# A change to a kernel

A Trainium2 kernel in raw Bass. Each change is traced through the code before it is run; then its result is given, and at the end why.

## The inputs

From the reference program:

~~~python
D_MODEL = 1024
BATCH = 1
SEQ = 256
DEPTH = 1
CHUNK = 64
CONV_K = 4
GDN_HEADS = D_MODEL // 128
GDN_DK = 128
GDN_DV = 128
GDN_QK = GDN_HEADS * GDN_DK
GDN_V = GDN_HEADS * GDN_DV
GDN_CONV_CH = 2 * GDN_QK + GDN_V
SSD_P = 64
SSD_HEADS = D_MODEL // SSD_P
SSD_G = 2
SSD_N = 128
SSD_INNER = SSD_HEADS * SSD_P
SSD_BC = SSD_G * SSD_N
SSD_CONV_CH = SSD_INNER + 2 * SSD_BC
MIX_WIDTH = GDN_V + SSD_INNER
IN_WIDTH = GDN_CONV_CH + GDN_V + 2 * GDN_HEADS + SSD_INNER + SSD_CONV_CH + SSD_HEADS
N_EXPERTS = 32
TOP_K = 4
D_FF = D_MODEL
SWIGLU_ALPHA = 1.702
SWIGLU_LIMIT = 7.0
EXPERT_BLOCK = 128
EPS = 1e-6
_first_inputs = first_inputs
_narrow_inputs = first_inputs
NSA_HEADS = 8
NSA_KV_GROUPS = 2
NSA_HEADS_PER_GROUP = NSA_HEADS // NSA_KV_GROUPS
NSA_HEAD_DIM = 64
CMP_BLOCK = 32
CMP_STRIDE = 16
CMP_RATIO = CMP_BLOCK // CMP_STRIDE
CMP_HIDDEN = 256
SLC_BLOCK = 64
SLC_TOPK = 16
WINDOW = 512
Q_BLOCK = 128
GLA_HEADS = 4
GLA_KEY_DIM = 64
GLA_VAL_DIM = 128
GLA_RANK = 16
def setup_inputs(seed=0):
    out = dict(first_inputs(seed))
    for name, value in second_inputs(seed + 1).items():
        if name != "x":
            out[name + "_2"] = value
    return out
def setup_inputs(seed=0):
    import zlib
    import numpy as np
    out = dict(_drawn_inputs(seed))
    spreads = {}
    factors = {'ssd_d': 8.0,
     'g_mix_2': 8.0,
     'cmp_pos_k_2': 38.218,
     'cmp_w1_k_2': 4.803,
     'cmp_b1_k_2': 64.0,
     'cmp_w2_k_2': 4.559,
     'cmp_b2_k_2': 64.0,
     'cmp_pos_v_2': 33.275,
     'cmp_b1_v_2': 33.64,
     'cmp_b2_v_2': 33.611,
     'gla_b_a_2': 8.0,
     'gla_norm_g_2': 8.0,
     'g_ffn_2': 5.455,
     'b_grp_2': 64.0,
     'b_exp_2': 24.296,
     'g_final_2': 8.287}
    for name, (base, spread) in spreads.items():
        noise = np.random.default_rng([zlib.crc32(name.encode()), seed]).standard_normal(out[name].shape)
        drawn = base * np.exp(spread * noise) if base else spread * noise
        out[name] = jnp.asarray(drawn.astype(out[name].dtype))
    for name, factor in factors.items():
        out[name] = (out[name] * factor).astype(out[name].dtype)
    return out
~~~

## The kernel

This version passes the check below. Parts that the changes do not touch are left out, as marked.

~~~python
import concourse.bass as bass
from concourse import mybir
from contextlib import ExitStack
import math
F32 = mybir.dt.float32
I32 = mybir.dt.int32
ALU = mybir.AluOpType
ACT = mybir.ActivationFunctionType
X_AXIS = mybir.AxisListType.X
P = 128
D = 1024
T = 2
# ... lines 13 to 17 left out
NE = 32
CAP = 64
# ... lines 20 to 24 left out
        self.eng, self.sem, self.n = eng, sem, 0
# ... lines 26 to 32 left out
def program(nc, a, out):
# ... lines 34 to 66 left out
    NL = 7
    masks = sb("masks", [P, NL + 3, P])
    neg_u = masks[:, NL, :]
    pos_l = masks[:, NL + 1, :]
    HB = P // 2
    BLOCKS = (slice(0, HB), slice(HB, P))
    ident2 = masks[:, NL - 1, 0:HB]
    gng = masks[:, NL + 2, :]
    arena = sb("arena", [P, 25600])
    ps = ctx.enter_context(nc.psum_tensor("ps", [P, 8, 512], F32))
    def ar(at, *dims):
        n = math.prod(dims)
        assert at + n <= 25600, (at, dims)
        v = arena[:, at:at + n]
        if len(dims) == 1:
            return v
        names = "abcd"[:len(dims)]
        pat = f"p ({' '.join(names)}) -> p {' '.join(names)}"
        return v.rearrange(pat, **dict(zip(names, dims)))
# ... lines 86 to 91 left out
    c_v, c_a, c_g = Chain(V, sem("vector_order")), Chain(A, sem("scalar_order")), Chain(G, sem("gpsimd_order"))
    def vv(ins):
        return c_v(ins)
    def aa(ins):
        return c_a(ins)
    def gg(ins):
        return c_g(ins)
# ... lines 99 to 102 left out
    def row_everywhere(ap):
        return ap.partition_broadcast(P)
    folds = sb("folds", [P, 76 + 2 * NE])
    pick, quarter, fold2 = folds[:, 0:36], folds[:, 36:40], folds[:, 40:76]
    tmp2 = folds[:, 76:76 + 2 * NE].rearrange("p (t e) -> p t e", t=T)
# ... lines 108 to 113 left out
    class Ring:
        def __init__(self, name):
            self.full = [sem(f"{name}_slot{s}_full") for s in range(SLOTS)]
# ... lines 117 to 126 left out
        def load(self, sp, upto):
            while self.sent < min(upto, len(self.chunks)):
# ... lines 129 to 131 left out
                if isinstance(src, list):
                    for i in range(2):
                        sp.dma_start(slot(s, k, w)[64 * i:64 * i + 64], src[i]).then_inc(self.full[s], 16)
                else:
                    sp.dma_start(slot(s, k, w), src).then_inc(self.full[s], 16)
                self.sent += 1
        def take(self, pe):
            _, (k, w), _, s, arrivals, _ = self.chunks[self.used]
            pe.wait_ge(self.full[s], arrivals)
# ... lines 141 to 144 left out
    s_ada = sem("ada_chunk_multiplied")
    s_unit = sem("ssd_projection_ready")
    s_gunit = sem("gdn_projection_ready")
    for i, j in enumerate((0, 2, 1, 3)):
        ra.add(cols(ada_w, 512 * j), (KD, 512), (s_ada, i + 1), i)
# ... lines 150 to 157 left out
    s_wout = sem("w_out_chunk_multiplied")
    def add_late(j, s):
        ra.add(cols(ada_w, 512 * j), (KD, 512), (s_ada, j + 1), s)
    def add_out(k, n, released, s):
        ra.add(a["w_out"][0][1024 * k:1024 * k + 1024, 512 * n:512 * n + 512]
               .rearrange("(k p) n -> p k n", p=P), (KD, 512), (s_wout, released), s)
# ... lines 164 to 201 left out
    def modulation_sums(pe, cond, bank):
# ... lines 203 to 207 left out
        last.then_inc(s_ada, 1)
# ... lines 209 to 234 left out
    with nc.Block() as block:
        @block.sync
        def _(sp):
# ... lines 238 to 248 left out
            for name, n in (("gdn_dt_bias", 8), ("ssd_dt_bias", 16), ("gdn_a_log", 8), ("ssd_a_log", 16), ("ssd_d", 16)):
                sp.dma_start(heads[:, at:at + n], row_everywhere(a[name][0])).then_inc(s_small, 16)
# ... lines 251 to 255 left out
        def _(pool):
# ... lines 257 to 269 left out
            gg(G.memset(masks[:, 0:NL + 1, :], 0.0))
            gg(G.memset(pos_l, 0.0))
            gg(G.tensor_tensor(ident2, ident[:, 0:HB], ident[:, HB:P], ALU.add))
            for lv in range(NL - 1):
                b = 1 << lv
                m = masks[:, lv, :].rearrange("p (n j) -> p n j", j=2 * b)
# ... lines 276 to 280 left out
                gg(G.tensor_tensor(masks[:, lv, 0:HB], masks[:, lv, 0:HB], masks[:, lv, HB:P], ALU.add))
# ... lines 282 to 352 left out
        def _(act):
            def take_sums(i):
                act.wait_ge(s_ada, i + 1)
# ... lines 356 to 460 left out
    with nc.Block() as block:
        @block.sync
        def _(sp):
            sp.dma_start(sng, row_everywhere(a["ssd_norm_g"][0])).then_inc(s_p3, 16)
# ... lines 465 to 676 left out
    over = [s for s in made if s not in [c_v.sem, c_a.sem, c_g.sem, s_ada, s_wout, s_part, s_comb, s_unit, s_gunit] + ra.full]
# ... lines 678 to 690 left out
    rw = ar(11776, KD, NE)
# ... lines 692 to 738 left out
    s_mixg = sem("gdn_mixed_ready")
    s_modt = sem("late_modulation_taken")
    s_mT = sem("mixed_transposed")
# ... lines 742 to 745 left out
    s_h2 = sem("second_normed_ready")
    s_h2T = sem("second_normed_transposed")
    s_h2Tt = sem("second_normed_transposed_taken")
    s_lp, s_lpt = sem("router_partial_logits"), sem("router_partial_logits_taken")
# ... lines 750 to 754 left out
    s_bdn = sem("down_bias_loaded")
    s_iota = sem("columns_numbered")
    s_one1, s_xg1 = sem("experts1_onehot_ready"), sem("experts1_gathered")
    s_bs1, s_GTt1 = sem("experts1_bias_selector_ready"), sem("experts1_gated_transposed_taken")
    s_y21 = sem("experts1_result_taken")
    s_bgu = sem("gate_up_biases_loaded")
    MAXP = T * P // CAP
    NI = MAXP * NE + 2
    slot_of = ar(13600, T, NI)
    gate_of = ar(13600 + T * NI, T, NI)
    iota_row = sb("iota_row", [P, 2, CAP])
    MAXP2 = T * P // CAP2
    NI2 = NE + QUAD
    slot_of2, gate_of2 = ar(13600, T, NI2), ar(13600 + T * NI2, T, NI2)
    iota_all = masks[:, 0:T, :].rearrange("p a b -> p (a b)")
# ... lines 770 to 791 left out
    def first_slots(dve, rank_bank, s_rank, s_slot, table):
# ... lines 793 to 796 left out
        vv(V.tensor_scalar(table[:, :, 0:NE], tmp2, -1.0, None, ALU.add))
# ... lines 798 to 810 left out
    def later_tables(pool, s_tables):
# ... lines 812 to 814 left out
        for b in range(1, MAXP):
            gg(G.tensor_copy(gate_of[:, :, b * NE:(b + 1) * NE], gate_of[:, :, 0:NE]))
        for b in range(1, MAXP):
            gg(G.tensor_scalar(slot_of[:, :, b * NE:(b + 1) * NE], tmp2, -1.0 - b * CAP, None, ALU.add))
# ... lines 819 to 835 left out
        for at, n in pieces:
            v = ar(at, n // w, w)
            rows += [v[:, r, :] for r in range(n // w)]
        return rows
    class ExpertLoads:
        def __init__(self, name, chunks, count, per_done, unroll, most, spare=()):
            self.name, self.chunks, self.count, self.per_done, self.unroll, self.most = name, chunks, count, per_done, unroll, most
            self.turn = count * unroll
            assert self.turn % ESLOTS == 0 and ESLOTS % per_done == 0
            self.steps, self.rounds = self.turn // per_done, self.turn // ESLOTS
            self.spare, self.shift = spare, len(spare)
            self.full = [sem(f"{name}_slot{n}_full") for n in range(ESLOTS)]
            self.spare_full = [sem(f"{name}_spare{n}_full") for n in range(self.shift)]
            self.s_done = sem(f"{name}_slots_multiplied")
        def load(self, sp, item, j):
            src, k, w = self.chunks(item + j // self.count)[j % self.count]
            n = (j - self.shift) % ESLOTS
            sp.dma_start(expert_slot(n, k, w), src).then_inc(self.full[n], 16)
        def load_first(self, sp, slots):
            for n, freed, count in slots:
                sp.wait_ge(freed, count)
                src, k, w = self.chunks(n // self.count)[n % self.count]
                if n < ESLOTS:
                    sp.dma_start(expert_slot(n, k, w), src).then_inc(self.full[n], 16)
                else:
                    row = 0
                    for at, size in self.spare[n - ESLOTS]:
                        sp.dma_start(ar(at, size // w, w), src[:, row:row + size // w, :]).then_inc(self.spare_full[n - ESLOTS], 16)
                        row += size // w
        def load_rest(self, sp, items, beside):
            n = sp.value_load(passes[0:1, 0:1], min_val=1, max_val=self.most)
            turns = items // self.unroll
            for j in range(ESLOTS + self.shift, self.turn):
                gone = j - ESLOTS if j >= 2 * ESLOTS + self.shift else j - ESLOTS - self.shift
                sp.wait_ge(self.s_done, gone // self.per_done + 1)
                self.load(sp, 0, j)
                if j == 2 * ESLOTS + self.shift:
                    beside(sp)
            def turn(item, base):
                for j in range(self.turn):
                    sp.wait_ge(self.s_done, base * self.steps + (j + self.turn - ESLOTS) // self.per_done + 1)
                    self.load(sp, item, j)
            with sp.Fori(0, turns - 1) as q:
                turn(q * self.unroll + self.unroll, q)
            with sp.If(n > 1):
                with sp.Fori(0, n - 1) as p:
                    turn(0, p * turns + turns - 1)
                    with sp.Fori(0, turns - 1) as q:
                        turn(q * self.unroll + self.unroll, p * turns + turns + q)
            return n
        def first_arrived(self, pe, c, u, k=KD, w=512):
            j = self.count * u + c
            if ESLOTS <= j < ESLOTS + self.shift:
                pieces = self.spare[j - ESLOTS]
                pe.wait_ge(self.spare_full[j - ESLOTS], 16 * len(pieces))
                return spare_slot(pieces, k, w)
            n, arrivals = (j, 1) if j < ESLOTS else ((j - self.shift) % ESLOTS, (j - self.shift) // ESLOTS + 1)
            pe.wait_ge(self.full[n], 16 * arrivals)
            v = expert_slot(n, k, w)
            return [v[:, r, :] for r in range(k)]
        def arrived(self, pe, c, turn, u, k=KD, w=512):
            j = self.count * u + c - self.shift
            pe.wait_ge(self.full[j % ESLOTS], turn * (16 * self.rounds) + 16 * (j // ESLOTS + 1))
            v = expert_slot(j % ESLOTS, k, w)
            return [v[:, r, :] for r in range(k)]
    halves = [slice(CAP * j, CAP * (j + 1)) for j in range(2)]
    def by_stripe(v):
        return v.rearrange("p (k q) -> p q k", k=KD)
    def one(w, e):
        return w[e] if isinstance(e, int) else w[bass.ds(e, 1)].rearrange("o r c -> (o r) c")
    w_gu, w_dn, b_gu = a["moe_w_gu"][0], a["moe_w_down"][0], a["moe_b_gu"][0]
    def gate_up_down(e):
        gu = one(w_gu, e).rearrange("(p k) n -> p k n", k=KD)
# ... lines 909 to 917 stand in the diff
        for t in range(T):
            for j in range(2):
                ins = V.tensor_scalar(onehot[:, t, halves[j]], iota_row[:, 0, :], slots(t, pair * 2 + j), None, ALU.is_equal)
        ins.then_inc(ready, 1)
    def gather_half(x_tok, onehot, half, bank, ready):
        for k4 in range(4):
            k = 4 * half + k4
            for t in range(T):
                last = M.matmul(ps[:, bank, k4 * P:(k4 + 1) * P], x_tok[:, t, k * P:(k + 1) * P],
                                onehot[:, t, :], start=(t == 0), stop=(t == T - 1))
        last.then_inc(ready, 1)
    def first_slot_of(t, i):
        return slot_of[:, t, i:i + 1]
    def any_slot_of(t, i):
        return slot_of[:, t, bass.ds(i, 1)]
    STEPS = [(lv, t, g) for lv in range(1, NL) for t in range(T) for g in range(2)]
    NSTEP = len(STEPS)
    BESIDE = {0: [("mt", 0)], 1: [("sum", 4)], 2: [("spread", 4), ("sum", 5)], 3: [("spread", 5)], 4: [("mt", 1)],
              5: [("out", 0, 0)], 7: [("out", 0, 1)], 8: [("sum", 6)], 9: [("spread", 6), ("sum", 7)], 10: [("spread", 7)],
              11: [("out", 1, 0)], 13: [("out", 1, 1)], 14: [("sum", 8)], 15: [("spread", 8), ("sum", 9)], 16: [("spread", 9)],
              17: [("sum", 10)], 18: [("spread", 10), ("sum", 11)], 19: [("spread", 11)]}
    def cell(b, h):
        return ps[:, b + h // 4, (h % 4) * P:(h % 4 + 1) * P]
    def four(b):
        return ps[:, b, :].rearrange("p (h m) -> p h m", h=4)
    def four_blocks(b):
        return ps[:, b, 0:4 * HB].rearrange("p (h m) -> p h m", h=4)
    def diagonal(m, g):
        return m[:, 4 * g:4 * g + 4, 0:HB]
    with nc.Block() as block:
        @block.sync
        def _(sp):
            sp.dma_start(gng, row_everywhere(a["gdn_norm_g"][0])).then_inc(s_gn, 16)
            ra.load(sp, 20)
            sp.dma_start(mods.rearrange("p a b -> p (a b)"), row_everywhere(a["ada_b"][0][2 * D:6 * D])).then_inc(s_p6, 16)
            sp.dma_start(rb, row_everywhere(a["router_b"][0])).then_inc(s_n2, 16)
            sp.wait_ge(s_grow, 1)
            sp.dma_start(n2g, row_everywhere(a["norm2_g"][0])).then_inc(s_n2, 16)
# ... lines 956 to 965 stand in the diff
                pool.sem_clear(s)
            for t in range(T):
                pool.wait_ge(s_L, t + 1)
                pool.wait_ge(s_lc, t + 1)
                G.tensor_tensor(LM[t][:, :, 0:HB], Lm[t][:, :, HB:P], rep(masks[:, 0, 0:HB], GH), ALU.mult).then_inc(s_lm, 1)
            for i, (lv, t, g) in enumerate(STEPS):
                if lv == NL - 1:
                    break
                if lv == 1:
                    pool.wait_ge(s_xi, t + 1)
                else:
                    pool.wait_ge(s_q1, i - 3)
                G.tensor_tensor(diagonal(LM[t], g), Lm[t][:, 4 * g:4 * g + 4, HB:P],
                                rep(masks[:, lv, 0:HB], 4), ALU.mult).then_inc(s_lm, 1)
                if i in (3, 7):
                    pool.wait_ge(s_qk, i // 4 + 1)
                    G.tensor_tensor(qkd[i // 4], qkd[i // 4], rep(tri_le[:, :], GH), ALU.mult).then_inc(s_qm, 1)
                if i in (11, 15):
                    tz = i // 4 - 2
                    pool.wait_ge(s_gn, 16)
                    zz = mix[:, tz, 0:D].rearrange("p (h m) -> p h m", h=GH)
                    G.tensor_tensor(zz, zz, rep(gng, GH), ALU.mult).then_inc(s_zg, 1)
            G.iota(iota_row[:, :, :], pattern=[[0, 2], [1, CAP]], base=0, channel_multiplier=0,
                   allow_small_or_imprecise_dtypes=True).then_inc(s_iota, 1)
            pool.wait_ge(s_nm, 2)
            later_tables(pool, s_tab1)
        @block.tensor
        def _(pe):
            def toks(t):
                return slice(t * P, (t + 1) * P)
            def decay_rows(t, b):
                for h in range(GH):
                    last = M.matmul(cell(b, h), gbc[t][:, h, :], tri_le[:, :], start=(h % 4 == 0), stop=False, skip_group_check=True)
                return last
            def decay_columns(t, b):
                for g in range(2):
                    last = M.matmul(ps[:, b + g, :], tri_le[:, :], bcast(dec[:, t, 4 * g:4 * g + 4], P), start=False, stop=True,
                                    skip_group_check=True)
                last.then_inc(s_grow, 1)
            def per_head(b, fn):
                for h in range(GH):
                    lhsT, rhs = fn(h)
                    last = M.matmul(cell(b, h), lhsT, rhs)
                return last
            def transpose_heads(b, c0, t):
                for h in range(GH):
                    last = M.transpose(cell(b, h), qkvT[:, c0 + h, toks(t)], ident[:, :])
                return last
            def transpose_inverse(b, t):
                pe.wait_ge(s_xi, t + 1)
                for h in range(GH):
                    for blk in BLOCKS:
                        last = M.matmul(ps[blk, b, h * HB:(h + 1) * HB], Xi[t][blk, h, 0:HB], ident[blk, blk])
                last.then_inc(s_xt, 1)
            for t in range(T):
                M.matmul(ps[:, 7, 16 * t:16 * t + 8], tri_le[:, :], dec[:, t, 0:8])
                last = M.matmul(ps[:, 7, 16 * t + 8:16 * t + 16], ones[:, :], dec[:, t, 0:8])
            last.then_inc(s_gam, 1)
            pe.wait_ge(s_gbc, 1)
            decay_rows(0, 0)
            decay_columns(0, 0)
            per_head(2, lambda h: (qkvT[:, 8 + h, toks(0)], qkvT[:, 8 + h, toks(0)])).then_inc(s_gkk, 1)
            pe.wait_ge(s_gx, 1)
            transpose_heads(6, 8, 0).then_inc(s_kT, 1)
            per_head(4, lambda h: (qkvT[:, 8 + h, toks(0)], qkvT[:, h, toks(0)])).then_inc(s_gqk, 1)
            pe.wait_ge(s_ab, 1)
            transpose_heads(0, 16, 0).then_inc(s_vT, 1)
            pe.wait_ge(s_gbc, 2)
            pe.wait_ge(s_L, 1)
            decay_rows(1, 2).then_inc(s_gr1, 1)
            pe.wait_ge(s_qd, 1)
            decay_columns(1, 2)
# ... lines 1038 to 1088 left out
            def beside(piece):
                kind, j = piece[0], piece[1]
                if kind == "mt":
# ... lines 1092 to 1098 left out
                    last.then_inc(s_mT, 1)
# ... lines 1100 to 1112 left out
                else:
# ... lines 1114 to 1122 left out
                    last.then_inc(s_wout, 1)
# ... lines 1124 to 1149 left out
            def mixed_transposes(t):
                pe.wait_ge(s_mixg, t + 1)
# ... lines 1152 to 1155 left out
                last.then_inc(s_mT, 1)
            def project(n, t):
                for k in range(KD):
                    last = M.matmul(ps[:, 4 * t + n, :], mixT[:, k, toks(t)], chunk[n][:, k, :], start=(k == 0), stop=(k == KD - 1))
                last.then_inc(s_wout, 1)
# ... lines 1161 to 1169 left out
            def normed_transposes(t):
                pe.wait_ge(s_h2, t + 1)
# ... lines 1172 to 1175 left out
            def partial_logits(t):
# ... lines 1177 to 1181 left out
                last.then_inc(s_lp, 1)
            def router_logits(t):
                pe.wait_ge(s_lpt, t + 1)
                M.matmul(ps[:, 5 + 2 * t, 0:NE], lgp[:, t, :], pick[:, 0:NE]).then_inc(s_lg, 1)
# ... lines 1186 to 1199 left out
            pe.wait_ge(s_one1, 1)
            for half in range(2):
                gather_half(h2, onehot1, half, 6 + half, s_xg1)
        @block.scalar
        def _(act):
# ... lines 1205 to 1236 left out
            def take_mixed(n, t, half):
                act.wait_ge(s_mT, n)
                A.activation(mixT[:, 8 * half:8 * half + 8, t * P:(t + 1) * P], banks(6, 2, KD, P), ACT.Copy).then_inc(s_mTt, 1)
            take_product(0)
            for i in range(NSTEP):
                if i + 1 < NSTEP:
                    take_product(i + 1)
                for piece in BESIDE.get(i, ()):
# ... lines 1245 to 1248 left out
                    elif piece[0] == "sum":
                        j = piece[1]
                        act.wait_ge(s_ada, j + 1)
# ... lines 1252 to 1269 left out
            for t in range(T):
# ... lines 1271 to 1273 left out
                act.wait_ge(s_lp, t + 1)
                A.activation(lgp[:, t, :], ps[:, 4 + 2 * t, 0:P], ACT.Copy).then_inc(s_lpt, 1)
            for t in range(T):
                act.wait_ge(s_nm, t + 1)
                A.activation(gate_of[:, t, 0:NE], lg[:, t, :], ACT.Exp, bias=nm[:, t:t + 1]).then_inc(s_el, 1)
        @block.vector
        def _(dve):
# ... lines 1281 to 1315 left out
            def take_part(n, t, b, done):
                dve.wait_ge(s_wout, done)
# ... lines 1318 to 1360 left out
                dve.wait_ge(s_osq, t + 1)
                V.tensor_reduce(oss[:, t, :], LM[t], X_AXIS, ALU.add).then_inc(s_oss, 1)
            def gated(t, b):
                dve.wait_ge(s_or, t + 1)
                vv(V.reciprocal(oss[:, t, :], oss[:, t, :]))
                vv(V.tensor_tensor(LM[t], banks(b, 2, GH, P), bcast(oss[:, t, :], P), ALU.mult))
                dve.wait_ge(s_zg, t + 1)
                zz = mix[:, t, 0:D].rearrange("p (h m) -> p h m", h=GH)
                V.tensor_tensor(zz, zz, LM[t], ALU.mult).then_inc(s_mixg, 1)
            squares(0)
            dve.wait_ge(s_ws, 1)
            dve.wait_ge(s_u1t, 1)
            V.tensor_tensor(Ug[1], Ug[1], banks(4, 2, GH, P), ALU.subtract).then_inc(s_u, 1)
            gated(0, 0)
            squares(1)
            gated(1, 2)
            def add_projected(t):
                for n in range(2):
                    take_part(n, t, 4 * t + n, 5 + 2 * t + n).then_inc(s_res, 1)
                    dve.wait_ge(s_res, 2 * t + n + 1)
            def norm(t):
                vv(V.tensor_tensor(h2w[t], x_res[:, t, :], mods[:, 2, :], ALU.mult))
                dve.wait_ge(s_rt2, t + 1)
                vv(V.reciprocal(ss2[:, t:t + 1], ss2[:, t:t + 1]))
                V.scalar_tensor_tensor(by_stripe(h2[:, t, :]), h2w[t].rearrange("p (q k) -> p q k", k=KD), ss2[:, t:t + 1],
                                       mods[:, 1, :].rearrange("p (q k) -> p q k", k=KD), ALU.mult, ALU.add).then_inc(s_h2, 1)
            def route(t):
                dve.wait_ge(s_lg, t + 1)
                vv(V.tensor_tensor(lg[:, t, :], ps[:, 5 + 2 * t, 0:NE], rb, ALU.add))
                select_top(dve, lg[:, t, :], 4, m8[:, t, :], sel[:, t, :], tmpe, s1)
                V.tensor_scalar(nm[:, t:t + 1], m8[:, t, 0:1], -1.0, None, ALU.mult).then_inc(s_nm, 1)
            add_projected(0)
            norm(0)
            add_projected(1)
            norm(1)
            route(0)
            route(1)
            first_slots(dve, 4, s_rk, s_tab1, slot_of)
            dve.wait_ge(s_iota, 1)
            make_onehot(onehot1, first_slot_of, 0, s_one1)
            dve.wait_ge(s_el, 2)
            vv(V.tensor_tensor(gate_of[:, :, 0:NE], gate_of[:, :, 0:NE], sel, ALU.mult))
            vv(V.tensor_reduce(gs, gate_of[:, :, 0:NE], X_AXIS, ALU.add))
            vv(V.reciprocal(gs, gs))
            V.tensor_tensor(gate_of[:, :, 0:NE], gate_of[:, :, 0:NE], bcast(gs, NE), ALU.mult).then_inc(s_tab1, 1)
            pass_count(4, CAP)
            V.memset(y21, 0.0).then_inc(s_y21, 1)
            V.memset(GT1, 0.0).then_inc(s_GTt1, 1)
            V.tensor_scalar(bsel1[0], bcast(quarter, CAP), pick[:, 0:1], None, ALU.mult).then_inc(s_bs1, 1)
    g2s = ar(23552, 512)
    cleared.extend(over)
    def experts(loads, x_tok):
        KH = 4
        NP = NE // 2
        UN = 4
        xgT = (ar(7168, KD, P), ar(8192, KD, P))
        tg, tu, sg, y = ar(9216, 512), ar(9728, 512), ar(10240, 512), ar(10752, 512)
        yT, y2 = ar(11264, KH, P), y21
        onehot, gated, GT, bsel = onehot1, ar(13056, T, P), GT1, bsel1
        name, s_done = loads.name, loads.s_done
        s_one, s_xg, s_bs, s_GTt, s_y2 = s_one1, s_xg1, s_bs1, s_GTt1, s_y21
        s_g2 = sem("output_modulation_ready")
        s_b64 = sem("bias_rows_cleared")
        s_gat = sem(f"{name}_gated_ready")
        s_xgt = sem(f"{name}_gathered_taken")
        s_g = sem(f"{name}_gate_clamped")
        s_sig = sem(f"{name}_sigmoid_ready")
        s_v = sem(f"{name}_up_steps")
        s_y = sem(f"{name}_hidden_ready")
        s_yT = sem(f"{name}_hidden_transposed")
        s_yTt = sem(f"{name}_hidden_transposed_taken")
        s_GT = sem(f"{name}_gated_transposed")
# ... lines 1433 to 1446 stand in the diff
            def _(pool):
                G.memset(bias_dn[halves[1], :], 0.0).then_inc(s_b64, 1)
                gg(G.tensor_copy(g2s[halves[0], :], mods[halves[0], 3, 0:512]))
                G.tensor_copy(g2s[halves[1], :], mods[halves[1], 3, 512:1024]).then_inc(s_g2, 1)
                for s in dead:
                    pool.sem_clear(s)
            @block.tensor
            def _(pe):
                def scatter():
                    for t in range(T):
                        for j in range(2):
                            last = M.matmul(ps[:, 2 * t + j, :], GT[halves[j], t, :], y2[halves[j], :], start=False, stop=False,
                                            skip_group_check=True)
                    return last
                pe.wait_ge(s_bgu, 64)
                n = pe.value_load(passes[0:1, 0:1], min_val=1, max_val=MAXP)
                def arrived(u, c, turn, k, w):
                    if turn is None:
                        return loads.first_arrived(pe, c, u, k, w)
                    return loads.arrived(pe, c, turn, u, k, w)
                def expert(u, turn):
                    i = u if turn is None else turn * UN + u
                    buf, ee = u // 2, u % 2
                    pe.wait_ge(s_bs, i + 1)
                    pe.wait_ge(s_GTt, i + 1)
                    for which in range(2):
                        for j in range(2):
                            M.matmul(ps[halves[j], 4 + which, :], bsel[ee][:, 2 * which + j, :], bias_all,
                                     start=True, stop=False)
                    if ee == 0:
                        pe.wait_ge(s_xgt, i + 2)
                    for s in range(4):
                        w = arrived(u, s, turn, 2, 2048)
                        for k2 in range(2):
                            k = 2 * s + k2
                            for which in range(2):
                                for j in range(2):
                                    at = 1024 * which + 512 * j
                                    last = M.matmul(ps[halves[j], 4 + which, :], xgT[buf][:, k, CAP * ee:CAP * ee + CAP],
                                                    w[k2][:, at:at + 512], start=False, stop=(k == KD - 1))
                        last.then_inc(s_done, 1)
                    if ee == 0:
                        pe.wait_ge(s_one, (0 if turn is None else turn * (UN // 2)) + buf + 2)
                    pe.wait_ge(s_y2, i + 1)
                    gather_half(x_tok, onehot, ee, 6, s_xg)
                    scatter()
                    pe.wait_ge(s_y, i + 1)
                    for k in range(KH):
                        last = M.transpose(ps[:, 7, k * P:(k + 1) * P], y[:, k * P:(k + 1) * P], ident[:, :])
                    last.then_inc(s_yT, 1)
                    pe.wait_ge(s_gat, i + 1)
                    for t in range(T):
                        last = M.transpose(ps[:, 5, t * P:(t + 1) * P], gated[:, t, :], ident[:, :])
                    last.then_inc(s_GT, 1)
                    pe.wait_ge(s_xgt, i + 3)
                    if turn is None and u == 0:
                        pe.wait_ge(s_bdn, 32)
                        pe.wait_ge(s_b64, 1)
                    for j in range(2):
                        M.matmul(ps[halves[j], 6, :], bsel[ee][:, j, :], bias_dn, start=True, stop=False)
                    pe.wait_ge(s_yTt, i + 1)
                    for k in range(2 * KH):
                        if k % KH == 0:
                            w = arrived(u, 4 + k // KH, turn, KH, 1024)
                        for j in range(2):
                            last = M.matmul(ps[halves[j], 6, :], yT[:, k % KH, halves[k // KH]],
                                            w[k % KH][:, 512 * j:512 * j + 512],
                                            start=False, stop=(k == 2 * KH - 1))
                        if k % KH == KH - 1:
                            last.then_inc(s_done, 1)
                for u in range(UN):
                    expert(u, None)
                with pe.Fori(1, n * (NE // UN)) as turn:
                    for u in range(UN):
                        expert(u, turn)
                pe.wait_ge(s_GTt, n * NE + 1)
                pe.wait_ge(s_y2, n * NE + 1)
                scatter()
                M.matmul(ps[:, 7, 0:P], ident[:, :], ident[:, :]).then_inc(s_GT, 1)
            @block.scalar
            def _(act):
                for half in range(2):
                    act.wait_ge(s_xg, half + 1)
                    A.activation(xgT[0][:, 4 * half:4 * half + 4, :], ps[:, 6 + half, :].rearrange("p (k m) -> p k m", k=4),
                                 ACT.Copy).then_inc(s_xgt, 1)
                n = act.value_load(passes[0:1, 0:1], min_val=1, max_val=MAXP)
                with act.Fori(0, n) as p:
                    with act.Fori(0, NE // UN) as q:
                        for u in range(UN):
                            i = p * NE + q * UN + u
                            buf, ee = u // 2, u % 2
                            act.wait_ge(s_g, i + 1)
                            A.activation(sg, tg, ACT.Sigmoid, scale=1.702).then_inc(s_sig, 1)
                            act.wait_ge(s_xg, i + 3)
                            A.activation(xgT[1 - buf][:, 4 * ee:4 * ee + 4, :], ps[:, 6, :].rearrange("p (k m) -> p k m", k=4),
                                         ACT.Copy).then_inc(s_xgt, 1)
                            act.wait_ge(s_GT, i + 1)
                            A.activation(GT, ps[:, 5, 0:2 * P].rearrange("p (t m) -> p t m", t=T), ACT.Copy).then_inc(s_GTt, 1)
                A.activation(small[:, 504:505], eps_t, ACT.Sqrt)
            @block.vector
            def _(dve):
                def select_bias(e, buf):
                    V.tensor_scalar(bsel[buf], bcast(quarter, CAP), pick[:, bass.ds(e, 1)], None, ALU.mult).then_inc(s_bs, 1)
                dve.wait_ge(s_g2, 1)
                n = dve.value_load(passes[0:1, 0:1], min_val=1, max_val=MAXP)
                with dve.Fori(0, n) as p:
                    with dve.Fori(0, NE // UN) as q:
                        for u in range(UN):
                            i = p * NE + q * UN + u
                            ee = u % 2
                            if u % 2 == 0:
                                dve.wait_ge(s_xg, i + 2)
                                make_onehot(onehot, any_slot_of, p * NP + q * (UN // 2) + u // 2 + 1, s_one)
                            dve.wait_ge(s_done, i * 6 + 1)
                            select_bias(q * UN + u + 1, 1 - ee)
                            for t in range(T):
                                ins = V.tensor_scalar(gated[:, t, :], iota_row.rearrange("p a b -> p (a b)"), slot_of[:, t, bass.ds(i, 1)],
                                                      gate_of[:, t, bass.ds(i, 1)], ALU.is_equal, ALU.mult)
                            ins.then_inc(s_gat, 1)
                            dve.wait_ge(s_done, i * 6 + 4)
                            V.tensor_scalar(tg, ps[:, 4, :], 7.0, None, ALU.min).then_inc(s_g, 1)
                            V.tensor_scalar(tu, ps[:, 5, :], 7.0, -7.0, ALU.min, ALU.max).then_inc(s_v, 1)
                            dve.wait_ge(s_v, i * 2 + 1)
                            V.scalar_tensor_tensor(tu, tu, 1.0, tg, ALU.add, ALU.mult).then_inc(s_v, 1)
                            dve.wait_ge(s_sig, i + 1)
                            dve.wait_ge(s_v, i * 2 + 2)
                            V.tensor_tensor(y.rearrange("p (k q) -> p q k", k=KH), tu.rearrange("p (q k) -> p q k", k=KH),
                                            sg.rearrange("p (q k) -> p q k", k=KH), ALU.mult).then_inc(s_y, 1)
                            dve.wait_ge(s_yT, i + 1)
# ... lines 1576 to 1582 stand in the diff
            0, 512, 640, 768, 896, 1024, 1152, 1280, 1304, 1560, 1816, 2328, 2344, 2856, 3880, 4904)
    ZW = C2.END
    STREAM = 4
    rb2 = Ring("pre2")
    s_z = sem("projection_unit_ready")
    s_cmp = sem("compressed_hidden_ready")
    s_pn = sem("sparse_branch_projected")
    s_pg = sem("gla_branch_projected")
    s_po = sem("output_projection_ready")
    w2 = a["w_in_2"][0]
    NZ = -(-ZW // 512)
    def z_width(j):
        return min(512, ZW - 512 * j)
    def add_z(j):
        rb2.add(cols(w2, 512 * j, z_width(j)), (KD, z_width(j)), (s_z, 2 * j + 2), len(rb2.chunks) % STREAM)
    for j in range(4):
        add_z(j)
    for i, kv in enumerate("kv"):
        rb2.add(a[f"cmp_w1_{kv}_2"][0].rearrange("(j p) n -> p j n", p=P), (16, 256), (s_cmp, i + 1), len(rb2.chunks) % STREAM)
    for j in range(4, NZ):
        add_z(j)
    rb2.add([a["w_proj_nsa_2"][0][256 * g:256 * g + 256, :].rearrange("(c d) n -> d c n", d=64) for g in range(2)],
            (4, 1024), (s_pn, 4), len(rb2.chunks) % STREAM)
    rb2.add(a["w_proj_gla_2"][0].rearrange("(k p) n -> p k n", p=P), (4, 1024), (s_pg, 2), len(rb2.chunks) % STREAM)
    for i in range(2):
        rb2.add(cols(a["w_out_2"][0], 512 * i), (KD, 512), (s_po, i + 1), len(rb2.chunks) % STREAM)
    fg, mg = ar(4096, D), ar(6144, D)
    s_p8 = sem("block8_parameters_loaded")
    pos_rows = ar(22836, P)
    s_p9 = sem("block_positions_loaded")
    count = len(given)
    experts(loads1, h2)
    spent = given[count:] + kept[3:]
    cleared.extend(dead)
    z = ar(2048, T, ZW)
    B = 11856
    un, acc_sb = slab(4, 0, T, D), slab(4, 2048, T, D)
    uT = slab(5, 0, KD, T * P)
    Fc = slab(4, 0, 2, 16, 32)
    qT2, kT2, cT2 = ar(B, 4, T * P), ar(B + 1024, 4, T * P), ar(B + 2048, 4, T * P)
    S = (ar(B + 3072, 1024), ar(B + 4096, 1024))
    hid_parts = ar(B + 4096, 2, 256)
    fold_blocks = ar(B + 10980, 2, 32)
    PT = ar(B + 5120, 1024)
    squares = ar(B + 3072, T, D)
    rope_in, rope_k = ar(B + 6144, 3, 32), ar(B + 6240, 3, 32)
    inv, posi, posf = ar(B + 6336, 32), ar(B + 6368, 4).bitcast(I32), ar(B + 6372, 4)
    w2c, b2c = ar(B + 6400, 2, 2, 64), ar(B + 6656, 2, 64)
    kc_, kdup = ar(B + 6784, 64), ar(B + 6848, P)
    oT_nsa = ar(B + 7168, 4, T * P)
    o_gla = ar(B + 8192, T, 512)
    rt = ar(B + 9216, 4, 256)
    hidT = ar(B + 10240, 4, P)
    kcT, vbd = ar(B + 10752, 64), ar(B + 10816, P)
    posT = ar(B + 10944, 36)
    assert B + 10980 == 22836
    caus = ar(B + 11108, P)
    cm = ar(B + 11236, T, 4, 64)
    valid = ar(B + 11748, 1)
    sg_nsa = ar(B + 11752, T, 24)
    nmax, rsum, rmax = ar(B + 11800, 8), ar(B + 11808, 8), ar(B + 11816, 8)
    trig = ar(B + 11824, 2, 3, 32)
    assert B + 12016 <= 24576
    ssx = small[:, 230:234]
    ss3 = small[:, 230:232]
    NH, NG, DH, NCB = 8, 2, 64, 15
    s_w2 = sem("compression_parameters_loaded")
    s_pos = sem("positions_loaded")
    s_pz = sem("positions_cleared")
    s_inv = sem("frequencies_ready")
    s_fs = sem("norm_squares_ready")
    s_fr = sem("norm_roots_ready")
# ... lines 1655 to 1800 left out
    loads2 = ExpertLoads("experts2", gate_up_down2, 3 * QUAD, 2, 2, MAXP2,
# ... lines 1802 to 1811 left out
    with nc.Block() as block:
        @block.sync
        def _(sp):
# ... lines 1815 to 1819 left out
            for i, kv in enumerate("kv"):
                sp.dma_start(w2c[:, i, :, :], a[f"cmp_w2_{kv}_2"][0].rearrange("(k p) n -> p k n", p=P)).then_inc(s_w2, 16)
                sp.dma_start(b2c[:, i, :], row_everywhere(a[f"cmp_b2_{kv}_2"][0])).then_inc(s_w2, 16)
            sp.dma_start(lrows[0:2, :], a["gla_b_a_2"][0].rearrange("(h p) -> h p", p=P)).then_inc(s_p10, 16)
            sp.dma_start(lng, row_everywhere(a["gla_norm_g_2"][0])).then_inc(s_p10, 16)
# ... lines 1825 to 1830 left out
            sp.dma_start(rb2_[:, 0:4], row_everywhere(a["b_grp_2"][0])).then_inc(s_p11, 16)
            sp.dma_start(rb2_[:, 4:36], row_everywhere(a["b_exp_2"][0])).then_inc(s_p11, 16)
            sp.dma_start(fgn, row_everywhere(a["g_ffn_2"][0])).then_inc(s_p11, 16)
# ... lines 1834 to 1836 left out
            loads2.load_first(sp, [(4, s_ls, NSUB), (5, s_ls, NSUB)] + ends[0:2] + [(8, s_mxT, 2)] + ends[2:4]
# ... lines 1838 to 2186 left out
        def _(act):
# ... lines 2188 to 2307 left out
            for t in range(T):
# ... lines 2309 to 2311 left out
                A.activation(gate_of2[:, t, 0:NE], lgm[:, t, :], ACT.Exp, bias=nm[:, t:t + 1]).then_inc(s_e12, 1)
        @block.vector
        def _(dve):
# ... lines 2315 to 2331 left out
            dve.wait_ge(s_p8, 32)
            V.tensor_tensor(acc_sb[:, 1, :], banks(2, 2, D), fg, ALU.mult).then_inc(s_xr, 1)
            dve.wait_ge(s_fs, 1)
            V.tensor_tensor(acc_sb[:, 0, :], banks(0, 2, D), fg, ALU.mult).then_inc(s_xr, 1)
# ... lines 2336 to 2340 left out
            for t in range(T):
                V.scalar_tensor_tensor(un[:, t, :], acc_sb[:, t, :], ssx[:, 2 + t:3 + t], mg, ALU.mult, ALU.mult).then_inc(s_un, 1)
# ... lines 2343 to 2542 left out
            vv(V.tensor_tensor(gate_of2[:, :, 0:NE], gate_of2[:, :, 0:NE], sel, ALU.mult))
            vv(V.tensor_reduce(gs, gate_of2[:, :, 0:NE], X_AXIS, ALU.add))
            vv(V.tensor_tensor(gs, gs, gsum, ALU.mult))
            vv(V.reciprocal(gs, gs))
            vv(V.tensor_tensor(gate_of2[:, :, 0:NE], gate_of2[:, :, 0:NE], bcast(gs, NE), ALU.mult))
            vv(V.tensor_copy(gate_of2[:, :, NE:NI2], gate_of2[:, :, 0:QUAD]))
            vv(V.tensor_scalar(slot_of2[:, :, NE:NI2], slot_of2[:, :, 0:QUAD], -float(CAP2), None, ALU.add))
# ... lines 2550 to 2560 left out
    def expert_quads(loads, x_tok):
        KH = 4
        NQ = NE // QUAD
        xgT, sg, y, yT = ar(7168, KD, P), ar(8192, 512), ar(8704, KH, P), ar(9216, KH, P)
        onehot, gated, GT, y2 = onehot2, ar(13056, T, P), GT2, y22
        name, s_done = loads.name, loads.s_done
# ... lines 2567 to 2575 left out
        with nc.Block() as block:
            @block.sync
            def _(sp):
                loads.load_rest(sp, NQ, lambda sp: sp.dma_start(gfin, row_everywhere(a["g_final_2"])).then_inc(s_p13, 16))
# ... lines 2580 to 2584 left out
            def _(pe):
# ... lines 2586 to 2597 left out
                def arrived(u, c, turn, k, w):
                    if turn is None:
                        return loads.first_arrived(pe, c, u, k, w)
                    return loads.arrived(pe, c, turn, u, k, w)
                def quad(u, turn):
# ... lines 2603 to 2605 left out
                    for which in range(2):
                        for pair in ((0, 1), (2, 3)):
# ... lines 2608 to 2612 left out
                            last.then_inc(s_done, 1)
# ... lines 2614 to 2635 left out
                    last.then_inc(s_done, 2)
# ... lines 2637 to 2645 left out
            def _(act):
# ... lines 2647 to 2651 left out
                with act.Fori(0, n) as p:
                    with act.Fori(0, NQ) as q:
                        i = p * NQ + q
                        act.wait_ge(s_done, i * 6 + 2)
                        A.activation(sg, ps[:, 4, :], ACT.Silu).then_inc(s_sig, 1)
                        act.wait_ge(s_done, i * 6 + 4)
# ... lines 2658 to 2664 left out
                        act.wait_ge(s_done, i * 6 + 6)
# ... lines 2666 to 2672 left out
            def _(dve):
                n = dve.value_load(passes[0:1, 0:1], min_val=1, max_val=MAXP2)
                with dve.Fori(0, n) as p:
                    with dve.Fori(0, NQ) as q:
                        i = p * NQ + q
                        dve.wait_ge(s_done, i * 6 + 2)
# ... lines 2679 to 2684 left out
                        dve.wait_ge(s_done, i * 6 + 4)
# ... lines 2686 to 2708 left out
~~~

## The check

Each version is built for the chip and then run in the instruction-level simulator with its race detector on. The run must end, and the outputs must be finite and agree with the reference within bounds. A version can fail by a data race, a semaphore race, a deadlock, NaN or inf, wrong values, a read of memory that it has not written, or a refusal by the build. The simulator fills memory that was never written with NaN and refuses most reads of bytes that still belong to an earlier tile.

## Change 1, to the kernel above

~~~diff
--- before.py
+++ after.py
@@ -909,9 +909,9 @@
         dn = one(w_dn, e)
         return ([(gu[:, 2 * j:2 * j + 2, :], 2, 2048) for j in range(4)]
                 + [(dn[512 * j:512 * j + 512, :].rearrange("(p k) n -> p k n", k=4), 4, 1024) for j in range(2)])
-    loads1 = ExpertLoads("experts1", gate_up_down, 6, 1, 4, MAXP)
-    bias_all, bias_dn = ar(5120, 512), ar(23040, 512)
-    bsel1 = (ar(5632, 4, CAP), ar(5888, 4, CAP))
+    loads1 = ExpertLoads("experts1", gate_up_down, 6, 1, 4, MAXP, [((0, 2048), (4096, 2048))])
+    bias_all, bias_dn = ar(24064, 512), ar(23040, 512)
+    bsel1 = [masks[:, 2 + 2 * i:4 + 2 * i, :].rearrange("p a b -> p (a b)").rearrange("p (s c) -> p s c", s=4) for i in range(2)]
     onehot1, GT1, y21 = ar(12800, T, P), ar(13312, T, P), ar(11776, 512)
     lgp = ar(12288, T, P)
     def make_onehot(onehot, slots, pair, ready):
@@ -956,10 +956,11 @@
             sp.wait_ge(s_vT, 2)
             sp.dma_start(rw, a["router_w"][0].rearrange("(p k) e -> p k e", p=P)).then_inc(s_n2, 16)
             ra.load(sp, len(ra.chunks))
-            sp.wait_ge(s_mT, 2)
+            loads1.load_first(sp, [(2, s_ada, 12), (3, s_mixg, 2), (4, s_mixg, 2), (5, s_mixg, 2), (0, s_wout, 7), (1, s_wout, 8)])
+            sp.wait_ge(s_h2, 2)
             for g in range(4):
                 sp.dma_start(bias_all[32 * g:32 * g + 32, :], b_gu[:, 512 * g:512 * g + 512]).then_inc(s_bgu, 16)
-            loads1.load_first(sp, [(2, s_ada, 12), (3, s_mixg, 2), (4, s_mixg, 2), (5, s_mixg, 2), (0, s_wout, 7), (1, s_wout, 8), (6, s_h2, 2), (7, s_lp, 2)])
+            loads1.load_first(sp, [(6, s_h2, 2), (7, s_lp, 2), (8, s_lp, 2)])
         @block.gpsimd
         def _(pool):
             for s in over:
@@ -1433,14 +1434,15 @@
         with nc.Block() as block:
             @block.sync
             def _(sp):
-                sp.dma_start(fg, row_everywhere(a["final_g"])).then_inc(s_p8, 16)
-                sp.dma_start(mg, row_everywhere(a["g_mix_2"][0])).then_inc(s_p8, 16)
+                def norm_weights(sp):
+                    sp.dma_start(fg, row_everywhere(a["final_g"])).then_inc(s_p8, 16)
+                    sp.dma_start(mg, row_everywhere(a["g_mix_2"][0])).then_inc(s_p8, 16)
                 for j in range(2):
                     sp.dma_start(bias_dn[32 * j:32 * j + 32, :], a["moe_b_down"][0][:, 512 * j:512 * j + 512]).then_inc(s_bdn, 16)
                 for i, kv in enumerate("kv"):
                     sp.dma_start(pos_rows[16 * i:16 * i + 16, :], a[f"cmp_pos_{kv}_2"][0].rearrange("(j i) d -> j (i d)", i=2)).then_inc(s_p9, 16)
                     sp.dma_start(pos_rows[32 + 2 * i:34 + 2 * i, :], a[f"cmp_b1_{kv}_2"][0].rearrange("(k p) -> k p", p=P)).then_inc(s_p9, 16)
-                n = loads.load_rest(sp, NE, lambda sp: None)
+                n = loads.load_rest(sp, NE, norm_weights)
                 sp.wait_ge(s_y, n * NE)
                 rb2.load(sp, STREAM)
             @block.gpsimd
@@ -1576,7 +1578,7 @@
                             V.tensor_copy(yT, ps[:, 7, :].rearrange("p (k m) -> p k m", k=KH)).then_inc(s_yTt, 1)
                             dve.wait_ge(s_done, i * 6 + 6)
                             V.tensor_tensor(y2, ps[:, 6, :], g2s, ALU.mult).then_inc(s_y2, 1)
-    kept = [c_v.sem, c_a.sem, c_g.sem, s_bdn, s_bgu, s_one1, s_xg1, s_bs1, s_GTt1, s_y21, loads1.s_done] + loads1.full
+    kept = [c_v.sem, c_a.sem, c_g.sem, s_bdn, s_bgu, s_one1, s_xg1, s_bs1, s_GTt1, s_y21, loads1.s_done] + loads1.full + loads1.spare_full
     dead = [s for s in made if s not in kept + over]
     class C2:
         Q, KC, VC, KS, VS, KW, VW, GATE, GQ, GK, GV, GA, GR, MA, MB, END = (
~~~

### Trace

1. The hunks, in order.
 - loads1 gains one spare, `[((0, 2048), (4096, 2048))]`. `bias_all` moves from arena 5120 to 24064. `bsel1` moves from arena 5632/5888 into `masks` planes 2-3 and 4-5.
 - First-phase sync queue: slots 2, 3, 4, 5, 0, 1 go ahead of the bias loads. The bias wait becomes `s_h2` 2 instead of `s_mT` 2. Slots 6, 7 and chunk 8 (the spare) follow.
 - Experts sync queue: the `fg` and `mg` loads move into `norm_weights`, passed as `beside`.
 - `kept` gains `loads1.spare_full`.

2. Constants. `first_arrived` and `load_first` take slots 0..7 as ordinary, and the old list runs to 7, so ESLOTS is taken as 8; its own line is left out. `turn` = 6*4 = 24, `per_done` = 1, `steps` = 24, `rounds` = 3, and `shift` is now 1. Both asserts hold (24 % 8 = 0, 8 % 1 = 0).

3. Is chunk 8 the right shape for the spare? `self.chunks(8 // 6)[8 % 6]` is expert 1, chunk 2: a `(2, 2048)` gate-up piece. Row 0 goes to `ar(0, 1, 2048)`, row 1 to `ar(4096, 1, 2048)`. Each increments `spare_full[0]` by 16. PE at u=1, c=2 has j=8, waits for 16*2 = 32 and gets rows through `spare_slot(pieces, 2, 2048)`. The printed tail of that helper yields one row per piece, so `w[0]` and `w[1]` exist. The 32 is the full total, so no partial DMA completion can meet it.

4. Refill of the first turn, `range(9, 24)`. j=9: slot (9-1)%8 = 0, gone = 0, wait `s_done` 1, and chunk 0 was slot 0. j=16: slot 7, gone = 7, wait 8. j=17: slot 0, gone = 9, wait 10, and chunk 9 held slot 0. j=23: slot 6, gone = 15, wait 16, and chunk 15 held slot 6. Every refill follows its reader.

5. Arrival counts. Slot 0 receives j=0, 9, 17; `first_arrived` asks for 16, then 16*(8//8+1) = 32, then 48. Slot 7 receives only j=7 and 16 in this turn: 16, 32. Does the negative index of the next turn break? At turn 1, c=0, u=0, j = -1: slot -1 % 8 = 7, and the count is 48 + 16*(-1//8 + 1) = 48. That is slot 7's third arrival, which `turn` sends at j=0 into `(0-1) % 8 = 7` after `s_done` 17; chunk 16 held that slot. Turn 1, j=0 (second chunk) asks slot 0 for 64, its fourth arrival. Last of a turn: c=5, u=3 gives j=22, slot 6, 48*turn + 48. In a middle turn 4, c=0 asks slot 7 for 192, its twelfth arrival: two in the first turn, three in each of turns 1 to 3, and the first of turn 4. The counts agree.

6. `beside` fires when j == 17, once, after the `s_done` 10 wait. `fg = ar(4096, D)` covers 4096..5120, the head of the second spare piece. Chunk 8 is multiplied when `s_done` is 9, and its increment sits on its last matmul; the Trainium skill's tensor page says matmuls complete in program order. So the overwrite is ordered after the reads. `s_p8` still totals 32, and vector waits for 32 in the later block. `mg` at 6144..7168 touches neither the spare nor `xgT` at 7168. The spare is never refilled.

7. Semaphore lifetime. The pool clears `dead` inside the experts block. Without the last hunk `spare_full` would be among them while PE waits on it; with it, the semaphore is kept and enters `spent` with the others through `kept[3:]`. The allocator's lines are left out, so the total cannot be formed; growth is one.

8. `bsel1` in `masks`. The shape is [P, 10, 128]; planes 2:4 and 4:6 each give 256 elements, equal to 4*CAP. `ident2` lives in plane 6, `neg_u` 7, `pos_l` 8, `gng` 9, `iota_all` in 0-1; none overlaps. Who still reads planes 2..5 when vector writes `bsel1[0]`? The pool reads `masks[:, lv, 0:HB]` for lv up to 5, each read ending in an `s_lm` increment that feeds the level products. Vector's write follows `dve.wait_ge(s_iota, 1)`, issued by the pool after those reads, and the routing results, which depend on the finished recursion. `bsel1[1]` is first written in the next block behind `s_done`. PE reads of `bsel[ee]` wait `s_bs`, and reuse by `select_bias(..., 1 - ee)` waits `s_done` i*6+1, which comes after the preceding expert's use. Later reads of planes 2..5 as masks are not printed.

9. `bias_all` at 24064..24576. `g2s` is 23552..24064 and `bias_dn` 23040..23552: adjacent, not overlapping. Four loads of 32 partitions fill all 128, `s_bgu` reaches 64, and PE waits for 64. Is the region free at `s_h2` 2? The earlier owner is left out; the wait covers anything whose last read is in or before `norm(1)`. The printed views of the later layout stop at B + 12016 = 23872, below it.

10. Is 4096..6144 free at `s_lp` 2? The old code loaded 5120..5632 after `s_mT` 2, so that part was free earlier. 4096..5120 had no printed reader after the block, since `fg` was written there at once in the next. Tail readers within the block after `s_lp` 2 are not printed for 4096..5120. `lgp` is at 12288, `slot_of` at 13600, `GT1` at 13312 and `y21` at 11776: none is there.

11. Is 0..2048 free at `s_lp` 2? No printed view names that range: phase-two `z` starts at 2048. The owner could be a residual or norm work area, declared in omitted lines. `norm(1)` precedes `s_h2` 2, which precedes `s_lp` 2 through the transposes, so reads in `norm` are covered. A PE read of the residual to seed banks 0..3 for the `start=False` scatters would sit in omitted lines, either before or after `partial_logits(1)`. The printed lines do not decide it.

12. Does the reordered sync queue hang? It now waits `s_ada` 12, `s_mixg` 2, `s_wout` 7 and 8, then `s_h2` 2 and `s_lp` 2. These are produced by PE and vector from data already loaded by `ra.load(sp, len(ra.chunks))`, and nothing in this block waits on `s_bgu`. No cycle forms. In the experts block, `s_bdn` and `s_p9` loads are issued before `load_rest`, so PE's `s_bdn` 32 is met without the first refill.

13. Weighing. Indexing, counts, the clear list and the `fg` overlap all close. The riskiest new access is the spare DMA into 0..2048 and 4096..6144. It is ordered by `(8, s_lp, 2)` behind `norm` and the router reads, and its reuse is closed by the j=17 `s_done` wait. The remaining doubt is an unseen late reader of 0..2048 or of 24064..24576, which would show as a data race. The forecast is a pass.

Verdict before the run: it passes the check (chance of passing: 76 in 100).

### Result

The version passed the check. It also gave the right result on a Trainium2 chip.

## Why change 1 passed

A near version failed with a semaphore race:

~~~text
SemaphoreRace: Pool (I-4014) clears semaphore 233:experts1_spare0_full from 32 to 0 but is not ordered after these increments of it, which may then land after it:
  SP (I-1597) (incremented it to 16)
  SP (I-1598) (incremented it to 32)
~~~

From that version to this one:

~~~diff
--- before.py
+++ after.py
@@ -1579,5 +1579,5 @@
                             dve.wait_ge(s_done, i * 6 + 6)
                             V.tensor_tensor(y2, ps[:, 6, :], g2s, ALU.mult).then_inc(s_y2, 1)
-    kept = [c_v.sem, c_a.sem, c_g.sem, s_bdn, s_bgu, s_one1, s_xg1, s_bs1, s_GTt1, s_y21, loads1.s_done] + loads1.full
+    kept = [c_v.sem, c_a.sem, c_g.sem, s_bdn, s_bgu, s_one1, s_xg1, s_bs1, s_GTt1, s_y21, loads1.s_done] + loads1.full + loads1.spare_full
     dead = [s for s in made if s not in kept + over]
     class C2:
~~~

The change gives `loads1` a semaphore that lives across two blocks. `load_first` sends chunk 8 as two DMAs from SP in the earlier block, each adding 16 to `spare_full[0]`. PE waits for the full 32 in the experts block, in `first_arrived`. In that block Pool runs `for s in dead: pool.sem_clear(s)`, and `dead` is everything in `made` outside `kept + over`.

The line that keeps this right ends `+ loads1.full + loads1.spare_full`. The near version lacks only its last term, so `experts1_spare0_full` falls into `dead`. The message shows Pool clearing it from 32 to 0, not ordered after the SP increments to 16 and to 32. The rule comes from the message: a clear must be ordered after the increments it wipes. By the code, PE's wait for 32 could also meet a cleared count and stall (not run).

The other new risk is data. `norm_weights` overwrites 4096..5120, the head of the second spare piece. It is issued at j = 17, behind the `s_done` 10 wait, while chunk 8 is finished at 9. Matmuls completing in program order, which the Trainium skill's tensor page states, makes that wait enough.

The trace in hindsight. The forecast was right. Step 7 decided it: it named the last hunk as what keeps the spare's semaphore off the clear list, though it spoke of PE's wait, while the message names the unordered SP increments. Steps 4 to 6 close the refill, arrival and `fg` risks, and their numbers recount correctly. Step 2 took 8 slots by inference, since the line for `ESLOTS` is left out. Steps 8 to 11 left open unseen readers of mask planes 2 to 5, of 0..2048, of 4096..5120 and of 24064..24576; the pass settles these for the simulator's race detector, and the chip run adds one correct result.

To carry over. When a change adds a semaphore that is incremented in one block and waited on in a later block that bulk-clears unused ones, check that the new semaphore is on the list exempt from the clear.
